# Transformer block: chunked delta-rule recurrence beside ALiBi attention, gated

A Trainium2 kernel in Tile, and a series of changes to it. Each change is traced through the code, then its result is given.

The kernel normalizes a 256 by 1024 input, transposes it on TensorE and splits activations and weights into high and low F32R parts, so that each projection is three matmuls per block accumulated in PSUM. `main` walks the projections, while the lanes `rw`, `att` and `nm` hold generators that `pump` advances between matmuls. The recurrence runs in four chunks of 64 tokens: `pair_phase` builds decayed keys and masked scores, `inverse_phase` inverts the triangular blocks, and `chunks_phase` carries the state from chunk to chunk. Attention, gates, up projections and the output projection with its norm follow. Tile generates every semaphore from the recorded reads and writes, and `after` and `one_group` add edges that fix only scheduling order.

## The inputs

The reference program's inputs, by name, type and shape:

~~~text
x: float32 [1, 256, 1024]
norm_pre: float32 [1, 1024]
norm_post: float32 [1, 1024]
w_in: float32 [1, 1024, 6272]
rw_mu: float32 [1, 1664]
rw_w0: float32 [1, 512]
rw_w_up: float32 [1, 64, 512]
rw_a0: float32 [1, 512]
rw_a_up: float32 [1, 64, 512]
rw_k_k: float32 [1, 512]
rw_k_a: float32 [1, 512]
rw_r_k: float32 [1, 512]
rw_ln_g: float32 [1, 512]
rw_ln_b: float32 [1, 512]
rw_vmix_down: float32 [0, 1024, 32]
rw_vmix_mu: float32 [0, 32]
rw_vmix_up: float32 [0, 32, 512]
rw_vmix0: float32 [0, 512]
w_up_att: float32 [1, 512, 1024]
w_up_rw: float32 [1, 512, 1024]
w_out: float32 [1, 1024, 1024]
~~~

## The kernel

This version passes the check below.

~~~python
from contextlib import ExitStack
import concourse.bass as bass
import concourse.tile as tile
from concourse import mybir
from concourse.masks import make_identity
from concourse._compat import with_exitstack
F32 = mybir.dt.float32
F32R = mybir.dt.float32r
BF16 = mybir.dt.bfloat16
AF = mybir.ActivationFunctionType
ALU = mybir.AluOpType
PSUM = bass.MemoryType.PSUM
DRAM = bass.MemoryType.DRAM
P = 128
T = 256
D = 1024
KD = D // P
NP = 4
C = 64
NCH = T // C
DECAY_SCALE = 0.6065306597126334
RMS_EPS = 1e-6
GN_EPS = 64e-5
BIG = 1e33
DMA_SLOTS, DMA_SLOTS2 = 9, 9
WBUFS = 4
WARM = 26
HP = 100000
HP_FROM = 5
R_ATT, R_SUB, R_CH = 0.32, 0.75, 0.62
NORM_SLOTS = 4
LORA_SLOTS = 4
LOOKAHEAD = 4
PV_NPRE, PV_MU, PV_W0, PV_A0, PV_KK, PV_KA, PV_RK, PV_LNG, PV_LNB = 0, 8, 21, 25, 29, 33, 37, 41, 45
PV_N = 49
@with_exitstack
def block_kernel(ctx: ExitStack, tc: tile.TileContext, x, wp, pv, lora, npost, out):
    nc = tc.nc
    const = ctx.enter_context(tc.tile_pool(name="const", bufs=1))
    wraw_p = ctx.enter_context(tc.tile_pool(name="wraw", bufs=4))
    whi_p = ctx.enter_context(tc.tile_pool(name="whi", bufs=WBUFS))
    wlo_p = ctx.enter_context(tc.tile_pool(name="wlo", bufs=WBUFS))
    tmp = ctx.enter_context(tc.tile_pool(name="tmp", bufs=2))
    ps_mm = ctx.enter_context(tc.tile_pool(name="ps_mm", bufs=3, space=PSUM))
    ps_sm = ctx.enter_context(tc.tile_pool(name="ps_sm", bufs=3, space=PSUM))
    ps_two = ctx.enter_context(tc.tile_pool(name="ps_two", bufs=1, space=PSUM))
    dram = ctx.enter_context(tc.tile_pool(name="dscratch", bufs=1, space=DRAM))
    def mmps():
        return ps_mm.tile([P, 512], F32, name="mmps")
    def smps():
        return ps_sm.tile([P, 512], F32, name="smps")
    def twops():
        return ps_two.tile([P, 2, 512], F32, name="twops")
    def ct(shape, name, dt=F32):
        return const.tile(shape, dt, name=name)
    def tt(shape, name, dt=F32, bufs=None):
        return tmp.tile(shape, dt, name=name, **({} if bufs is None else {"bufs": bufs}))
    def hp(on=True):
        return tc.high_priority(HP if on else 0)
    def tg():
        return tmp.tile([P, T], F32, name="gen", bufs=10)
    def p4(ps):
        return ps[:, 0:NP * C].rearrange("p (q n) -> p q n", q=NP)
    pvt = ct([P, PV_N], "pvt")
    nc.scalar.dma_start(out=pvt, in_=pv)
    nc.scalar.preload_act_table_set("sigmoid_and_others")
    xt = [tt([P, D], "slot") for _ in range(2)]
    for i in range(2):
        nc.sync.dma_start(out=xt[i], in_=x[i * P:(i + 1) * P, :])
    lor = ct([P, 2, 512], "gz")
    def pvc(off, j):
        return pvt[:, off + j:off + j + 1]
    ident = ct([P, P], "ident")
    make_identity(nc, ident)
    mhalf = ct([P, NP], "mhalf")
    nc.gpsimd.memset(mhalf, -0.5)
    wz = tt([P, P], "rk", bufs=1).bitcast(BF16)
    nc.vector.memset(wz, 0.0)
    wps = smps()
    for _ in range(WARM):
        nc.tensor.matmul(out=wps[:, 0:256], lhsT=wz[:, 0:P], rhs=wz, start=True, stop=True)
    ready = []
    issued = [0]
    last_split = []
    def split_tiles(b):
        if b >= wp.shape[0] - 4:
            return last_split.pop(0)
        return whi_p.tile([P, 1024], F32R, name="whi"), wlo_p.tile([P, 1024], F32R, name="wlo")
    def wfetch(halves=False):
        raw = wraw_p.tile([P, 1024], F32, name="wraw")
        for sl in (slice(0, 512), slice(512, 1024)) if halves else (slice(0, 1024),):
            nc.sync.dma_start(out=raw[:, sl], in_=wp[issued[0]][:, sl])
        issued[0] += 1
        return raw, *split_tiles(issued[0] - 1)
    def wsplit(w, a, b):
        raw, hi, lo = w
        cast = nc.scalar.copy(out=hi[:, a:b], in_=raw[:, a:b])
        nc.vector.tensor_tensor(out=lo[:, a:b], in0=raw[:, a:b], in1=hi[:, a:b], op=ALU.subtract)
        return cast
    def wblock():
        while len(ready) < LOOKAHEAD and issued[0] < wp.shape[0]:
            w = wfetch()
            with hp(issued[0] > HP_FROM):
                wsplit(w, 0, 1024)
            ready.append(w[1:])
        return ready.pop(0)
    def mm3(o, lh, ll, rh, rl, first, last):
        nc.tensor.matmul(out=o, lhsT=lh, rhs=rh, start=first, stop=False)
        nc.tensor.matmul(out=o, lhsT=lh, rhs=rl, start=False, stop=False)
        nc.tensor.matmul(out=o, lhsT=ll, rhs=rh, start=False, stop=last)
    hh = ct([P, KD, T], "hh", F32R)
    hl = ct([P, KD, T], "hl", F32R)
    ss = ct([P, 4], "ss")
    rs = ct([P, 2], "rs")
    sq = [tt([P, NCH, P], "ar").rearrange("p a b -> p (a b)") for _ in range(2)]
    first = [wfetch(halves=n == 0) for n in range(4)]
    started = [mmps() for _ in range(3)]
    ET = mybir.EngineType
    with tc.manual_schedule(engines={ET.Activation, ET.DVE, ET.PE, ET.Pool}):
        for i in range(2):
            nc.scalar.activation(out=sq[0], in_=xt[i][:, 0:512], func=AF.Square, scale=1.0 / 32, accum_out=ss[:, 2 * i:2 * i + 1])
            nc.vector.scalar_tensor_tensor(out=sq[1], in0=xt[i][:, 512:D], scalar=1.0 / D, in1=xt[i][:, 512:D], op0=ALU.mult, op1=ALU.mult,
                                           accum_out=ss[:, 2 * i + 1:2 * i + 2])
            r = rs[:, i:i + 1]
            nc.vector.tensor_scalar(out=r, in0=ss[:, 2 * i:2 * i + 1], scalar1=ss[:, 2 * i + 1:2 * i + 2], scalar2=RMS_EPS, op0=ALU.add, op1=ALU.add)
            normed = nc.gpsimd.tensor_tensor(out=r, in0=r, in1=mhalf[:, 0:1], op=ALU.pow)
        def x_scale(i, a, b, eng):
            if eng is nc.scalar:
                nc.scalar.activation(out=xt[i][:, a:b], in_=xt[i][:, a:b], func=AF.Identity, scale=rs[:, i:i + 1])
            else:
                eng.tensor_scalar(out=xt[i][:, a:b], in0=xt[i][:, a:b], scalar1=rs[:, i:i + 1], scalar2=None, op0=ALU.mult)
        x_scale(0, 0, 512, nc.vector)
        x_scale(0, 512, D, nc.scalar)
        x_scale(1, 0, 384, nc.vector)
        x_scale(1, 384, 768, nc.scalar)
        x_scale(1, 768, D, nc.vector)
        omu = ct([P, 13], "omu")
        nc.vector.tensor_scalar(out=omu, in0=pvt[:, PV_MU:PV_MU + 13], scalar1=-1.0, scalar2=1.0, op0=ALU.mult, op1=ALU.add)
        oka = ct([P, 4], "oka")
        nc.vector.tensor_scalar(out=oka, in0=pvt[:, PV_KA:PV_KA + 4], scalar1=-1.0, scalar2=1.0, op0=ALU.mult, op1=ALU.add)
        nkk = ct([P, 4], "nkk")
        nc.vector.tensor_scalar(out=nkk, in0=pvt[:, PV_KK:PV_KK + 4], scalar1=-1.0, scalar2=None, op0=ALU.mult)
        two = twops()
        banks = [two[:, 0], two[:, 1]] + [smps() for _ in range(3)]
        place = [(0, 0), (1, 0), (2, 0), (2, 1), (3, 0), (3, 1), (4, 0), (4, 1)]
        xps = [banks[b][:, h * T:(h + 1) * T] for b, h in place]
        def x_tr(i, j):
            nc.tensor.transpose(out=xps[j][:, i * P:(i + 1) * P], in_=xt[i][:, j * P:(j + 1) * P], identity=ident)
        def x_evac(j):
            nc.scalar.activation(out=hh[:, j, :], in_=xps[j], func=AF.Identity, scale=pvc(PV_NPRE, j))
            nc.vector.scalar_tensor_tensor(out=hl[:, j, :], in0=xps[j], scalar=pvc(PV_NPRE, j), in1=hh[:, j, :],
                                           op0=ALU.mult, op1=ALU.subtract)
        def mm_hi(n, k):
            ws = first[n][1][:, k * P:(k + 1) * P]
            nc.tensor.matmul(out=started[n][:, 0:T], lhsT=ws, rhs=hh[:, k, :], start=(k == 0), stop=False)
            nc.tensor.matmul(out=started[n][:, 0:T], lhsT=ws, rhs=hl[:, k, :], start=False, stop=False)
        def mm_lo(n):
            nc.vector.tensor_tensor(out=first[n][2], in0=first[n][0], in1=first[n][1], op=ALU.subtract)
            for k in range(KD):
                nc.tensor.matmul(out=started[n][:, 0:T], lhsT=first[n][2][:, k * P:(k + 1) * P], rhs=hh[:, k, :], start=False, stop=(k == KD - 1))
        for i in range(2):
            for j in range(KD):
                x_tr(i, j)
        nc.vector.tensor_copy(out=first[0][1][:, 0:512], in_=first[0][0][:, 0:512])
        for j in range(5):
            x_evac(j)
            mm_hi(0, j)
            if j == 1:
                nc.vector.tensor_copy(out=first[0][1][:, 512:D], in_=first[0][0][:, 512:D])
        nc.scalar.copy(out=first[1][1], in_=first[1][0])
        for j in range(5):
            mm_hi(1, j)
        for j in range(5, KD):
            x_evac(j)
            mm_hi(0, j)
            mm_hi(1, j)
        nc.scalar.copy(out=first[2][1], in_=first[2][0])
        mm_lo(0)
        for k in range(KD):
            mm_hi(2, k)
        mm_lo(1)
        mm_lo(2)
        split_3 = wsplit(first[3], 0, 1024)
    ready.append(first[3][1:])
    nc.sync.dma_start(out=lor, in_=lora.rearrange("r (n c) -> r n c", n=2))
    with tc.issue_after(normed.ins):
        onesb = ct([P, P], "onesb")
        nc.gpsimd.memset(onesb, 0.0)
        nc.gpsimd.memset(onesb[0:64, 0:64], 1.0)
        nc.gpsimd.memset(onesb[64:128, 64:128], 1.0)
        cent = ct([P, 64], "cent")
        for h in range(2):
            nc.gpsimd.tensor_scalar(out=cent[64 * h:64 * h + 64, :], in0=ident[64 * h:64 * h + 64, 64 * h:64 * h + 64],
                                    scalar1=1.0, scalar2=-1.0 / 64, op0=ALU.mult, op1=ALU.add)
        msk = ct([P, P], "msk")
        nc.gpsimd.memset(msk, 1.0)
        for h in range(2):
            nc.gpsimd.affine_select(out=msk[64 * h:64 * h + 64, 0:64], in_=msk[64 * h:64 * h + 64, 0:64], pattern=[[1, 64]],
                                    compare_op=ALU.is_gt, fill=0.0, base=0, channel_multiplier=-1)
            nc.gpsimd.affine_select(out=msk[64 * h:64 * h + 64, 64:128], in_=msk[64 * h:64 * h + 64, 64:128], pattern=[[1, 64]],
                                    compare_op=ALU.is_ge, fill=0.0, base=0, channel_multiplier=-1)
        rst = ct([P, T], "rst")
        nc.gpsimd.memset(rst, 1.0)
        nc.gpsimd.memset(rst.rearrange("p (c t) -> p c t", c=NCH)[:, :, 0:1], 0.0)
        dist = ct([P, T], "dist")
        nc.gpsimd.iota(dist, pattern=[[-1, T]], base=P, channel_multiplier=1, allow_small_or_imprecise_dtypes=True)
        nc.gpsimd.affine_select(out=dist, in_=dist, pattern=[[-1, T]], compare_op=ALU.is_ge, fill=BIG, base=P, channel_multiplier=1)
        qsc = ct([P, NP], "qsc")
        for h in range(8):
            nc.gpsimd.memset(qsc[64 * (h % 2):64 * (h % 2) + 64, h // 2:h // 2 + 1], -0.125 * 2.0 ** (h + 1))
    lanes = []
    def pump():
        for lane in lanes:
            lane.pump()
    def proj_tile():
        if started:
            return started.pop(0)[:, 0:T]
        hi, lo = wblock()
        ps = mmps()
        for k in range(KD):
            mm3(ps[:, 0:T], hi[:, k * P:(k + 1) * P], lo[:, k * P:(k + 1) * P], hh[:, k, :], hl[:, k, :], k == 0, k == KD - 1)
            if k in (2, 4, 7):
                pump()
        return ps[:, 0:T]
    def shift(ps, m, dst):
        with hp():
            nc.scalar.activation(out=dst, in_=ps, func=AF.Identity, scale=omu[:, m:m + 1])
            nc.vector.scalar_tensor_tensor(out=dst[:, 1:T], in0=ps[:, 0:T - 1], scalar=pvc(PV_MU, m), in1=dst[:, 1:T],
                                           op0=ALU.mult, op1=ALU.add)
    ARE = ct([P, NP, NCH, P], "ARE")
    ARO = ct([P, NP, NCH, P], "ARO")
    SCE = ct([P, NP, NCH, P], "SCE")
    SCO = ct([P, NP, NCH, P], "SCO")
    BK = ct([P, NP, NCH, 3 * C], "BK")
    BKt = ct([P, 3, 2, NP, C], "BKt")
    SVE = ct([P, NCH, NP, C], "SVE")
    SVO = ct([P, NCH, NP, C], "SVO")
    UVE = ct([P, NCH, NP, C], "UVE")
    UVO = ct([P, NCH, NP, C], "UVO")
    X64 = ct([P, NP, NCH, C], "X64")
    Gc = ct([P, NP, NCH, 1], "Gc")
    bonv = ct([P, NP, T], "bonv")
    nc.gpsimd.memset(BK[0:64, :, :, 2 * C:3 * C], 0.0)
    nc.gpsimd.memset(SVE[0:64, 0], 0.0)
    nc.gpsimd.memset(SVO[64:128, 0], 0.0)
    nc.gpsimd.memset(X64[32:64, :, :, 0:32], 0.0)
    nc.gpsimd.memset(X64[96:128, :, :, 0:32], 0.0)
    dn = dram.tile([64, 32, 32], F32, name="dn")
    wda = ct([P, T], "wda")
    lrs = ct([P, 2, 512], "yah", F32R)
    wax = ct([P, 2, 2, T], "yal", F32R)
    LH = (slice(0, 64), slice(64, 128))
    with tc.issue_after(split_3.ins):
        nc.scalar.copy(out=lrs, in_=lor)
    for n in range(2):
        nc.gpsimd.tensor_tensor(out=lrs[LH[1 - n], n], in0=lor[LH[1 - n], n], in1=lrs[LH[1 - n], n], op=ALU.subtract)
    sgs, aas = [], []
    sga, aaa = ct([P, NP, T], "qT"), ct([P, NP, T], "kT")
    def c4(ap):
        return ap.rearrange("p (c t) -> p c t", c=NCH)
    def wda_phase():
        ps = proj_tile()
        shift(ps, 12, wda)
        both = tt([P, 512], "ysb", bufs=1).rearrange("p (n t) -> p n t", n=2)
        nc.scalar.activation(out=both[LH[0], 0], in_=wda[LH[0]], func=AF.Tanh)
        nc.gpsimd.tensor_copy(out=both[LH[1], 1], in_=wda[LH[1]])
        for n in range(2):
            nc.sync.dma_start(out=both[LH[1 - n], n], in_=both[LH[n], n])
        nc.scalar.copy(out=wax[:, 0], in_=both)
        nc.vector.tensor_tensor(out=wax[:, 1], in0=both, in1=wax[:, 0], op=ALU.subtract)
    last_sig, last_soft = [], []
    def after(e, last):
        tc.add_manual_dep(e.ins, last[-1].ins.name, mybir.DependencyInfo(mybir.DependencyClass.NoSync, mybir.DependencyReason.DATA),
                          reason="table order")
    def one_group(mms):
        for m in mms[1:]:
            after(m, mms[:1])
    def lora_phase():
        for _ in range(LORA_SLOTS):
            yield
        for p in range(NP):
            pl = smps().rearrange("p (n t) -> p n t", n=2)
            fs = slice(p * P, (p + 1) * P)
            for n in range(2):
                for i in range(2):
                    nc.tensor.matmul(out=pl[:, n], lhsT=lrs[:, n, fs], rhs=wax[:, i, n], start=(i == 0), stop=(i == 1))
            for n, (dst, off, lst) in enumerate(((sga, PV_W0, sgs), (aaa, PV_A0, aas))):
                last_sig.append(nc.scalar.activation(out=dst[:, p, :], in_=pl[:, n], func=AF.Sigmoid, bias=pvc(off, p)))
                lst.append(dst[:, p, :])
            yield
    ks, rs_, vs = [None] * NP, [None] * NP, [None] * NP
    def k_phase(p):
        ps = proj_tile()
        k = tt([P, T], "k")
        shift(ps, 4 + p, k)
        ks[p] = k
    def r_phase(p):
        ps = proj_tile()
        r = tt([P, T], "r")
        shift(ps, p, r)
        rs_[p] = r
    def v_phase(p):
        ps = proj_tile()
        v = tt([P, T], "v")
        shift(ps, 8 + p, v)
        vs[p] = v
    def pair_phase(p):
        k2 = tg()
        nc.scalar.activation(out=k2, in_=ks[p], func=AF.Square, scale=pvc(PV_KK, p))
        cs = tg()
        nc.vector.tensor_tensor_scan(out=cs, data0=rst, data1=sgs[p], initial=0.0, op0=ALU.mult, op1=ALU.add)
        Gl = tt([P, NCH, C + 1], "Gl")
        nc.gpsimd.memset(Gl[:, :, 0:1], 1.0)
        after(nc.scalar.activation(out=Gl[:, :, 1:C + 1], in_=c4(cs), func=AF.Exp, scale=-DECAY_SCALE), last_sig)
        nc.scalar.activation(out=Gc[:, p], in_=c4(cs)[:, :, C - 1:C], func=AF.Exp, scale=-DECAY_SCALE)
        gi = tg()
        nc.scalar.activation(out=gi, in_=cs, func=AF.Exp, scale=DECAY_SCALE)
        yield
        mm = nc.tensor.matmul
        pn = smps()[:, 0:T]
        mm(out=pn, lhsT=onesb, rhs=k2, start=True, stop=True)
        kap = tg()
        nc.vector.scalar_tensor_tensor(out=kap, in0=ks[p], scalar=pvc(PV_KK, p), in1=aas[p], op0=ALU.mult, op1=ALU.mult)
        km = tg()
        nc.scalar.activation(out=km, in_=aas[p], func=AF.Identity, scale=pvc(PV_KA, p), bias=oka[:, p:p + 1])
        nc.vector.tensor_tensor(out=km, in0=km, in1=ks[p], op=ALU.mult)
        yield
        ar = tt([P, NCH, P], "ar")
        nc.vector.scalar_tensor_tensor(out=ar[:, :, 0:C], in0=c4(ks[p]), scalar=nkk[:, p:p + 1], in1=Gl[:, :, 0:C], op0=ALU.mult, op1=ALU.mult)
        nc.vector.tensor_tensor(out=ar[:, :, C:2 * C], in0=c4(rs_[p]), in1=Gl[:, :, 1:C + 1], op=ALU.mult)
        nc.sync.dma_start(out=ARE[0:64, p], in_=ar[0:64])
        nc.sync.dma_start(out=ARO[64:128, p], in_=ar[64:128])
        rn = tg()
        nc.vector.tensor_scalar(out=rn, in0=pn, scalar1=1e-24, scalar2=None, op0=ALU.max)
        nc.vector.reciprocal(out=rn, in_=rn)
        nc.gpsimd.tensor_tensor(out=rn, in0=rn, in1=gi, op=ALU.mult)
        yield
        nc.vector.tensor_tensor(out=BK[:, p, :, C:2 * C], in0=c4(km), in1=c4(gi), op=ALU.mult)
        nc.vector.tensor_tensor(out=BK[:, p, :, 0:C], in0=c4(kap), in1=c4(rn), op=ALU.mult)
        nc.sync.dma_start(out=BK[64:128, p, :, 2 * C:3 * C], in_=BK[64:128, p, :, 0:C])
        rk = tg()
        nc.vector.scalar_tensor_tensor(out=rk, in0=rs_[p], scalar=pvc(PV_RK, p), in1=km, op0=ALU.mult, op1=ALU.mult)
        yield
        pb = smps()
        mm(out=pb[:, 0:T], lhsT=onesb, rhs=rk, start=True, stop=True)
        bv = tg()
        nc.vector.tensor_tensor(out=bv, in0=pb[:, 0:T], in1=vs[p], op=ALU.mult)
        for h in range(2):
            nc.sync.dma_start(out=bonv[LH[p % 2], p // 2 * 2 + h, :], in_=bv[LH[h]])
        yield
        scs = twops().rearrange("p h (c n) -> p h c n", c=NCH)
        pvv = p4(smps())
        mms = []
        for c in range(NCH):
            for half in range(2):
                for h in (1, 0):
                    o = h ^ half
                    mms.append(mm(out=scs[LH[o], h, c, :], lhsT=BK[LH[h], p, c, C * (h + o):C * (h + o + 1)], rhs=ar[LH[h], c, :], start=True, stop=True))
        for c in range(NCH):
            mms.append(mm(out=pvv[64:128, c, :], lhsT=vs[p][0:64, c * C:(c + 1) * C], rhs=cent[0:64, :], start=True, stop=True))
            mms.append(mm(out=pvv[0:64, c, :], lhsT=vs[p][64:128, c * C:(c + 1) * C], rhs=cent[64:128, :], start=True, stop=True))
        one_group(mms)
        for sl, a, b in ((slice(64, 128), SVE, UVE), (slice(0, 64), SVO, UVO)):
            nc.scalar.copy(out=a[sl, :, p, :], in_=pvv[sl])
            nc.sync.dma_start(out=b[sl, :, p, :], in_=a[sl, :, p, :])
        for sc, kd, sct, kr in ((scs[:, 0], ARE, SCE, LH[1]), (scs[:, 1], ARO, SCO, LH[0])):
            nc.vector.tensor_tensor(out=sct[:, p], in0=sc, in1=msk.unsqueeze(1).broadcast_to([P, NCH, P]), op=ALU.mult)
            nc.sync.dma_start(out=kd[kr, p], in_=sct[kr, p])
            nc.gpsimd.memset(sct[kr, p], 0.0)
        for q in range(4):
            o = 32 * (q % 2)
            nc.sync.dma_start(out=dn[16 * q + 4 * p:16 * q + 4 * p + 4].rearrange("b s t -> s b t"),
                              in_=[SCE, SCO][q // 2][32 * q:32 * q + 32, p, :, o:o + 32])
        yield
    def bkt_phase(c):
        for p in range(NP):
            nc.scalar.activation(out=BK[:, p, c, :], in_=BK[:, p, c, :], func=AF.Identity, scale=Gc[:, p, c, :])
        for h in range(2):
            sl = slice(64 * h, 64 * h + 64)
            ps = p4(smps())
            for p in range(NP):
                nc.tensor.transpose(out=ps[:, p, :], in_=BK[sl, p, c, C * h:C * h + P], identity=ident[sl, sl])
            nc.scalar.copy(out=BKt[:, c, h], in_=ps)
    def inverse_phase():
        dx, dt_ = (dram.tile([64, 32, 32], F32, name=n) for n in ("dx", "dt"))
        tb = tt([P, 32, 32], "slot")[0:64]
        nc.gpsimd.memset(tb, 0.0)
        nc.gpsimd.memset(tb.rearrange("b s t -> b (s t)")[:, 0:1024:33], 1.0)
        fl = tt([P, 32, 32], "slot")[0:64]
        nc.gpsimd.dma_start(out=fl, in_=dn)
        for c in range(DMA_SLOTS):
            if c < NCH - 1:
                bkt_phase(c)
            yield
        yield R_SUB
        for s in range(31):
            n = 31 - s
            pr = tg()[0:64, 0:n * (s + 1)].rearrange("b (t j) -> b t j", j=s + 1)
            nc.vector.tensor_tensor(out=pr, in0=fl[:, s, s + 1:32].unsqueeze(2).broadcast_to([64, n, s + 1]),
                                    in1=tb[:, s, 0:s + 1].unsqueeze(1).broadcast_to([64, n, s + 1]), op=ALU.mult)
            nc.vector.tensor_tensor(out=tb[:, s + 1:32, 0:s + 1], in0=tb[:, s + 1:32, 0:s + 1], in1=pr, op=ALU.add)
            yield
        yield 1.0
        xb = tt([P, 32, 32], "slot")[0:64]
        nc.vector.tensor_copy(out=xb, in_=tb.rearrange("b t j -> b j t"))
        for dst, src in ((dx, xb), (dt_, tb)):
            nc.gpsimd.dma_start(out=dst, in_=src)
        for q in range(4):
            for src, o in ((dx, 0), (dt_, 32)) if q % 2 == 0 else ((dx, 32),):
                nc.gpsimd.dma_start(out=X64[32 * q:32 * q + 32, :, :, o:o + 32].rearrange("s p c t -> s (p c) t"),
                                    in_=src[16 * q:16 * q + 16].rearrange("b s t -> s b t"))
        for _ in range(DMA_SLOTS2):
            yield
        yps = smps().rearrange("p (q c n) -> p q c n", q=NP, c=NCH)
        for p in range(NP):
            for c in range(NCH):
                for r0 in (0, 64):
                    nc.tensor.matmul(out=yps[r0 + 32:r0 + 64, p, c, :], lhsT=[SCE, SCO][r0 // 64][r0:r0 + 32, p, c, 32:64], rhs=X64[r0:r0 + 32, p, c, 32:64],
                                     start=True, stop=True)
        ysb = tt([P, 512], "ysb", bufs=1).rearrange("p (q c n) -> p q c n", q=NP, c=NCH)
        nc.scalar.copy(out=ysb[32:64], in_=yps[32:64])
        nc.vector.tensor_copy(out=ysb[96:128], in_=yps[96:128])
        yield
        xps = smps().rearrange("p (q c n) -> p q c n", q=NP, c=NCH)
        one_group([nc.tensor.matmul(out=xps[r0:r0 + 32, p, c, :], lhsT=ysb[r0 + 32:r0 + 64, p, c, :],
                                    rhs=X64[r0 + 32:r0 + 64, p, c, 32:64], start=True, stop=True)
                   for p in range(NP) for c in range(NCH) for r0 in (64, 0)])
        nc.scalar.copy(out=X64[0:32, :, :, 32:64], in_=xps[0:32])
        nc.vector.tensor_copy(out=X64[64:96, :, :, 32:64], in_=xps[64:96])
        yield
    EV = (0, slice(0, 64), ARE, SVE, UVE, SCE)
    OD = (1, slice(64, 128), ARO, SVO, UVO, SCO)
    mm = nc.tensor.matmul
    def chunk_in(c):
        w = p4(smps())
        mms = [mm(out=w[fs, p, :], lhsT=AR[:, p, c, 0:C], rhs=SV[:, c, p, :], start=True, stop=True)
               for p in range(NP) for h, fs, AR, SV, UV, SC in (OD, EV)]
        wsb = p4(tg())
        nc.scalar.copy(out=wsb, in_=w)
        return wsb, mms
    def chunk_out(c, late=True):
        o = p4(smps())
        mms = []
        for p in range(NP):
            for n in range(2):
                for h, fs, AR, SV, UV, SC in (EV, OD) if late else (OD, EV):
                    a, b = ((AR, SV), (SC, UV))[n ^ (not late)]
                    mms.append(mm(out=o[fs, p, :], lhsT=a[:, p, c, C:2 * C], rhs=b[:, c, p, :], start=(n == 0), stop=(n == 1)))
        o2, osb = p4(tg()), p4(tg())
        nc.scalar.activation(out=o2, in_=o, func=AF.Square)
        nc.scalar.copy(out=osb, in_=o)
        nm.gens.append(norm_chunk(c, osb, o2))
        return mms
    def chunks_phase():
        wsb, mms = chunk_in(0)
        one_group(mms)
        yield R_CH
        for c in range(NCH):
            u = twops()
            uo = [p4(u[:, h]) for h in range(2)]
            one_group([mm(out=uo[h][fs, p, :], lhsT=X64[fs, p, c, :], rhs=wsb[fs, p, :], start=True, stop=True)
                       for p in range(NP) for h, fs, AR, SV, UV, SC in (EV, OD)])
            nc.scalar.copy(out=UVE[0:64, c], in_=uo[0][0:64])
            nc.vector.tensor_copy(out=UVO[64:128, c], in_=uo[1][64:128])
            dec = p4(tg())
            if c and c < NCH - 1:
                for h, fs, AR, SV, UV, SC in (EV, OD):
                    nc.gpsimd.tensor_tensor(out=dec[fs], in0=SV[fs, c], in1=Gc[fs, :, c, :].broadcast_to([64, NP, C]), op=ALU.mult)
            yield
            if c == NCH - 1:
                one_group(chunk_out(c, late=False))
                yield
                break
            s = p4(smps())
            one_group([mm(out=s[fs, p, :], lhsT=BKt[:, c, h, p, :], rhs=UV[:, c, p, :], start=True, stop=True)
                       for p in range(NP) for h, fs, AR, SV, UV, SC in (OD, EV)])
            for h, fs, AR, SV, UV, SC in (EV, OD):
                dst = SV[fs, c + 1]
                if c:
                    nc.vector.tensor_tensor(out=dst, in0=s[fs], in1=dec[fs], op=ALU.add)
                else:
                    nc.vector.tensor_copy(out=dst, in_=s[fs])
            yield
            wsb, mms = chunk_in(c + 1)
            one_group(mms + chunk_out(c))
            yield
    def norm_chunk(c, osb, o2):
        ts = slice(c * C, (c + 1) * C)
        rv = tt([P, NP], "rv")
        nc.vector.tensor_reduce(out=rv, in_=o2, op=ALU.add, axis=mybir.AxisListType.X)
        nc.vector.tensor_scalar(out=rv, in0=rv, scalar1=1.0 / 64, scalar2=GN_EPS, op0=ALU.mult, op1=ALU.add)
        nc.gpsimd.tensor_tensor(out=rv, in0=rv, in1=mhalf, op=ALU.pow)
        nc.vector.tensor_tensor(out=osb, in0=osb, in1=rv.unsqueeze(2).broadcast_to([P, NP, C]), op=ALU.mult)
        for _ in range(NORM_SLOTS):
            yield
        of = p4(smps())
        for a in range(2):
            nc.tensor.transpose(out=of[:, 2 * a:2 * a + 2, :], in_=osb[:, 2 * a:2 * a + 2, :], identity=ident)
        on = p4(tg())
        nc.vector.tensor_tensor(out=on, in0=of, in1=gzl[0][:, :, ts], op=ALU.mult)
        nc.vector.tensor_tensor(out=on, in0=on, in1=bonv[:, :, ts], op=ALU.add)
        split(on, yb[0][:, :, ts], yb[1][:, :, ts])
        yield
    qk = []
    vtk = ct([P, 2, 512], "vtk")
    yah = ct([P, NP, T], "yah", F32R)
    yal = ct([P, NP, T], "yal", F32R)
    def av_phase():
        pa = [mmps(), mmps()]
        for b in range(4):
            hi, lo = wblock()
            for i in range(2):
                for kk in range(2):
                    k = 2 * b + kk
                    ts = slice(i * P, (i + 1) * P)
                    wsl = slice(kk * 512, (kk + 1) * 512)
                    mm = [(hh, hi), (hl, hi), (hh, lo)]
                    if i or kk:
                        pump()
                    for n, (a, w) in enumerate(mm):
                        nc.tensor.matmul(out=pa[i], lhsT=a[:, k, ts], rhs=w[:, wsl], start=(k == 0 and n == 0), stop=(k == KD - 1 and n == 2))
            if b < 3:
                yield
        for i in range(2):
            with hp():
                nc.scalar.copy(out=vtk[:, i, :], in_=pa[i])
        yield
    att_o, att_all, gzl = {}, [], []
    lgs, pts = {}, {}
    def att_scores(p):
        qT, kT = qk
        s = twops()
        one_group([nc.tensor.matmul(out=s[:, i, c0:c0 + n], lhsT=qT[LH[i], p, q0:q0 + P], rhs=kT[LH[i], p, 0:n], start=True, stop=True)
                   for q0, n, c0 in ((0, P, 0), (P, T, P)) for i in (1, 0)])
        for i in range(2):
            h = 2 * p + i
            lg = tt([P, 384], "lg")
            mn = tt([P, 2], "mn", bufs=3)
            sl_ = 2.0 ** -(h + 1)
            nc.vector.tensor_tensor_reduce(out=lg[:, 0:P], in0=s[:, i, 0:P], in1=dist[:, P:T], scale=sl_, scalar=3e38,
                                           op0=ALU.add, op1=ALU.min, accum_out=mn[:, 0:1])
            nc.vector.tensor_tensor_reduce(out=lg[:, P:P + T], in0=s[:, i, P:P + T], in1=dist, scale=sl_, scalar=3e38,
                                           op0=ALU.add, op1=ALU.min, accum_out=mn[:, 1:2])
            l = tt([P, 2], "l", bufs=3)
            nc.scalar.activation(out=lg[:, 0:P], in_=lg[:, 0:P], func=AF.Exp, scale=-1.0, bias=mn[:, 0:1], accum_out=l[:, 0:1])
            nc.scalar.activation(out=lg[:, P:P + T], in_=lg[:, P:P + T], func=AF.Exp, scale=-1.0, bias=mn[:, 1:2], accum_out=l[:, 1:2])
            nc.vector.reciprocal(out=l, in_=l)
            nc.scalar.activation(out=lg[:, 0:P], in_=lg[:, 0:P], func=AF.Identity, scale=l[:, 0:1])
            last_soft[:] = [nc.scalar.activation(out=lg[:, P:P + T], in_=lg[:, P:P + T], func=AF.Identity, scale=l[:, 1:2])]
            lgs[h] = lg
    def att_transpose(p):
        for h in (2 * p, 2 * p + 1):
            tp = smps()
            for b in range(3):
                nc.tensor.transpose(out=tp[:, b * P:(b + 1) * P], in_=lgs[h][:, b * P:(b + 1) * P], identity=ident)
            pts[h] = tt([P, 384], "pt")
            nc.scalar.copy(out=pts[h], in_=tp[:, 0:384])
    def att_values(p):
        o = smps()
        one_group([nc.tensor.matmul(out=o[LH[i], t0:T], lhsT=vtk[:, b, p * P + i * 64:p * P + i * 64 + 64], rhs=pts[2 * p + i][:, c0:c0 + T - t0],
                                    start=(b == 0), stop=(b == 1)) for b, t0, c0 in ((0, 0, 0), (1, P, T)) for i in (1, 0)])
        if p == 0:
            att_all.append(ct([P, NP, T], "gz"))
        att_o[p] = att_all[0][:, p, :]
        nc.scalar.copy(out=att_o[p], in_=o[:, 0:T])
    def att_phase():
        for p in range(NP + 2):
            if 2 <= p:
                att_values(p - 2)
            yield
            if 1 <= p <= NP:
                att_transpose(p - 1)
            yield
            if p < NP:
                att_scores(p)
            yield
    def silu(ps, sg):
        with hp():
            after(nc.scalar.activation(out=sg, in_=ps, func=AF.Sigmoid), last_soft)
            nc.vector.tensor_tensor(out=sg, in0=ps, in1=sg, op=ALU.mult)
        return sg
    def split(src, hi, lo):
        nc.scalar.copy(out=hi, in_=src)
        nc.vector.tensor_tensor(out=lo, in0=src, in1=hi, op=ALU.subtract)
    uac = []
    yb, us = [], []
    def gate(dst):
        ps = proj_tile()
        with hp():
            nc.scalar.activation(out=dst, in_=ps, func=AF.Sigmoid)
    def up_pair(j0, yh, yl, done):
        hi, lo = wblock()
        for j in range(2):
            ps = mmps()[:, 0:T]
            for k in range(NP):
                ws = slice((j * NP + k) * P, (j * NP + k + 1) * P)
                mm3(ps, hi[:, ws], lo[:, ws], yh[:, k, :], yl[:, k, :], k == 0, k == NP - 1)
                if k == 1 or (k == 3 and j == 0):
                    pump()
            done(j0 + j, ps)
    def ua(j):
        return uac[j // NP][:, j % NP, :]
    grw = []
    def up_att_done(j, ps):
        with hp():
            nc.vector.tensor_tensor(out=ua(j), in0=ps, in1=ua(j), op=ALU.mult)
    def up_rw_done(j, ps):
        with hp():
            g = grw[0][:, j, :]
            nc.vector.tensor_tensor(out=g, in0=ps, in1=g, op=ALU.mult)
            nc.vector.tensor_tensor(out=g, in0=g, in1=ua(j), op=ALU.add)
            split(g, us[0][:, j, :], us[1][:, j, :])
    class Lane:
        def __init__(self):
            self.gens, self.rate, self.credit = [], 1.0, 0.0
        def pump(self):
            self.credit += self.rate
            while self.credit >= 1:
                self.credit -= 1
                self.step()
        def step(self):
            while self.gens:
                try:
                    r = next(self.gens[0])
                    if r is not None:
                        self.rate = r
                    return
                except StopIteration:
                    self.gens.pop(0)
        def drain(self):
            while self.gens:
                self.step()
    rw, att, nm = Lane(), Lane(), Lane()
    lanes += [rw, att]
    def main():
        wda_phase()
        rw.gens.append(lora_phase())
        yield
        for p in range(NP):
            k_phase(p)
            yield
            r_phase(p)
            yield
            v_phase(p)
            rw.gens.append(pair_phase(p))
            yield
        yield from av_phase()
        rw.drain()
        rw.gens += [inverse_phase(), chunks_phase()]
        qk.extend(ct([P, NP, T], n) for n in ("qT", "kT"))
        qT, kT = qk
        for p in range(NP):
            ps = proj_tile()
            with hp():
                nc.scalar.activation(out=qT[:, p, :], in_=ps, func=AF.Identity, scale=qsc[:, p:p + 1])
            yield
            ps = proj_tile()
            with hp():
                nc.scalar.copy(out=kT[:, p, :], in_=ps)
            if p == 0:
                att.rate = R_ATT
                att.gens.append(att_phase())
            yield
        zg = ct([P, 3, NP, T], "BK")
        for p in range(3 * NP):
            ps = proj_tile()
            with hp():
                nc.scalar.copy(out=zg[:, p // NP, p % NP, :], in_=ps)
            yield
        att.drain()
        for p in range(NP):
            z = silu(proj_tile(), tg())
            at = att_o[p]
            nc.vector.tensor_tensor(out=at, in0=at, in1=z, op=ALU.mult)
            split(at, yah[:, p, :], yal[:, p, :])
            yield
        grw.append(zg[:, 1:3].rearrange("p a c t -> p (a c) t"))
        gz = ct([P, NP, T], "gz")
        gzl.append(gz)
        for p in range(NP):
            z = tg()
            after(nc.scalar.activation(out=z, in_=zg[:, 0, p, :], func=AF.Sigmoid), last_soft)
            nc.vector.tensor_tensor(out=z, in0=zg[:, 0, p, :], in1=z, op=ALU.mult)
            nc.scalar.activation(out=gz[:, p, :], in_=z, func=AF.Identity, scale=pvc(PV_LNG, p))
            nc.vector.scalar_tensor_tensor(out=bonv[:, p, :], in0=bonv[:, p, :], scalar=pvc(PV_LNB, p), in1=z, op0=ALU.add, op1=ALU.mult)
        yb.extend([tt([P, NP, T], "slot", F32R) for _ in range(2)])
        lanes.append(nm)
        uac.extend([ct([P, NP, T], "qT"), ct([P, NP, T], "kT")])
        for j in range(0, KD, 2):
            for n in range(2):
                gate(ua(j + n))
                yield
            up_pair(j, yah, yal, up_att_done)
            after(nc.scalar.activation(out=grw[0][:, j:j + 2, :], in_=grw[0][:, j:j + 2, :], func=AF.Sigmoid), last_soft)
            yield
        rw.drain()
        nm.drain()
        us.extend([ct([P, KD, T], "ARE", F32R), ct([P, KD, T], "ARO", F32R)])
        for j in range(0, KD, 2):
            up_pair(j, yb[0], yb[1], up_rw_done)
            yield
    for _ in main():
        pass
    uh, ul = us
    res = [ct([P, D], "SVE"), ct([P, D], "SVO")]
    for i in range(2):
        nc.sync.dma_start(out=res[i], in_=x[i * P:(i + 1) * P, :])
    npo = ct([P, D], "X64")
    nc.gpsimd.dma_start(out=npo, in_=npost.partition_broadcast(P))
    yall = ct([P, 2, D], "SCE")
    lt = [ct([P, 2, D], n, F32R) for n in ("hh", "hl", "SCO")] + [ct([P, 1, D], n, F32R) for n in ("qT", "kT")]
    last_split.extend([(lt[0][:, 0], lt[2][:, 0]), (lt[0][:, 1], lt[2][:, 1]), (lt[1][:, 0], lt[3][:, 0]), (lt[1][:, 1], lt[4][:, 0])])
    sso = ct([P, 2, 3], "sso")
    def out_mm(ps, b, hi, lo, i, c0, n):
        ts = slice(i * P, (i + 1) * P)
        for kk in range(2):
            k = 2 * b + kk
            wsl = slice(kk * 512 + c0, kk * 512 + c0 + n)
            for m, (a, w) in enumerate([(uh, hi), (ul, hi), (uh, lo)]):
                nc.tensor.matmul(out=ps, lhsT=a[:, k, ts], rhs=w[:, wsl], start=(k == 0 and m == 0), stop=(k == KD - 1 and m == 2))
    def collect(ps, i, c0, n, s):
        junk = tt([P, 512], "ar")[:, 0:n]
        nc.scalar.activation(out=junk, in_=ps, func=AF.Square, accum_out=sso[:, i, s:s + 1])
        nc.vector.tensor_tensor(out=yall[:, i, c0:c0 + n], in0=ps, in1=npo[:, c0:c0 + n], op=ALU.mult)
    def finish(i, parts):
        r = tt([P, 2], "rfin")
        if parts == 3:
            nc.vector.tensor_tensor(out=sso[:, i, 0:1], in0=sso[:, i, 0:1], in1=sso[:, i, 1:2], op=ALU.add)
        nc.vector.tensor_scalar(out=r[:, 1:2], in0=sso[:, i, 0:1], scalar1=1.0 / D, scalar2=RMS_EPS, op0=ALU.mult, op1=ALU.add)
        r = r[:, 0:1], r[:, 1:2]
        nc.scalar.activation(out=r[0], in_=sso[:, i, parts - 1:parts], func=AF.Sqrt, scale=1.0 / D, bias=r[1])
        nc.vector.reciprocal(out=r[0], in_=r[0])
        for c0, n, eng in ((0, 512, nc.sync), (512, 256, nc.scalar), (768, 256, nc.sync)):
            cs_ = slice(c0, c0 + n)
            nc.vector.scalar_tensor_tensor(out=yall[:, i, cs_], in0=yall[:, i, cs_], scalar=r[0], in1=res[i][:, cs_], op0=ALU.mult, op1=ALU.add)
            eng.dma_start(out=out[i * P:(i + 1) * P, cs_], in_=yall[:, i, cs_])
    py = [mmps(), mmps()]
    for b in range(4):
        hi, lo = wblock()
        for i in range(2):
            out_mm(py[i], b, hi, lo, i, 0, 512)
    for i in range(2):
        collect(py[i], i, 0, 512, 0)
    blocks = [wblock() for _ in range(4)]
    ps = mmps()
    for b in range(4):
        out_mm(ps, b, *blocks[b], 0, 0, 512)
    collect(ps, 0, 512, 512, 1)
    finish(0, 2)
    for q in range(2):
        ps = mmps()[:, 0:T]
        for b in range(4):
            out_mm(ps, b, *blocks[b], 1, q * T, T)
        collect(ps, 1, 512 + q * T, T, 1 + q)
    finish(1, 3)
def pack(inputs):
    import numpy as np
    a = {k: np.asarray(v) for k, v in inputs.items()}
    w = a["w_in"][0].reshape(KD, P, -1)
    feat = lambda c0: w[:, :, c0:c0 + P].transpose(1, 0, 2).reshape(P, 1024)
    wide = lambda m, c0, b: m[2 * b:2 * b + 2, :, c0:c0 + 512].transpose(1, 0, 2).reshape(P, 1024)
    blocks = [feat(2048 + 1536)]
    for p in range(NP):
        for c0 in (2048 + 512, 2048, 2048 + 1024):
            blocks.append(feat(c0 + p * P))
    blocks += [wide(w, 1024, b) for b in range(4)]
    for p in range(NP):
        for c0 in (0, 512):
            blocks.append(feat(c0 + p * P))
    perm = np.arange(512).reshape(2, 2, 2, 64).transpose(0, 2, 1, 3).reshape(NP, P)
    blocks += [w[:, :, 3712 + f].transpose(1, 0, 2).reshape(P, 1024) for f in perm]
    blocks += [feat(c0 + p * P) for c0, n in ((5248, KD), (1536, NP)) for p in range(n)]
    ups = []
    for n, rows in (("w_up_att", np.arange(512).reshape(NP, P)), ("w_up_rw", perm)):
        u = a[n][0][rows].reshape(NP, P, KD, P)
        ups.append([u[:, :, j:j + 2].transpose(1, 2, 0, 3).reshape(P, 1024) for j in range(0, KD, 2)])
    for j in range(0, KD, 2):
        blocks += [feat(4224 + (j + n) * P) for n in range(2)]
        blocks.append(ups[0][j // 2])
    blocks += ups[1]
    wo = a["w_out"][0].reshape(KD, P, D)
    blocks += [wide(wo, n * 512, b) for n in range(2) for b in range(4)]
    wp = np.stack(blocks)
    cols = [a[n][0].reshape(-1, P) for n in ("norm_pre", "rw_mu", "rw_w0", "rw_a0", "rw_k_k", "rw_k_a", "rw_r_k")]
    cols += [a[n][0].reshape(-1)[perm] for n in ("rw_ln_g", "rw_ln_b")]
    pv = np.concatenate(cols, axis=0).T
    return {
        "x": a["x"][0],
        "wp": wp,
        "pv": np.ascontiguousarray(pv),
        "lora": np.concatenate([np.tile(a[n][0], (2, 1)) for n in ("rw_w_up", "rw_a_up")], axis=1),
        "npost": a["norm_post"][0],
    }
def kernel(**inputs):
    import concourse.bacc as _bacc
    from concourse.bass_utils import run_bass_kernel_spmd as _run
    nc = _bacc.Bacc("TRN2", target_bir_lowering=False, num_devices=1)
    arrays, args = {}, []
    for name, a in pack(inputs).items():
        arrays[f"in_{name}_dram"] = a
        args.append(nc.dram_tensor(f"in_{name}_dram", a.shape, mybir.dt.from_np(a.dtype), kind="ExternalInput").ap())
    out = nc.dram_tensor("out_0_dram", (T, D), F32, kind="ExternalOutput").ap()
    with tile.TileContext(nc) as tc:
        block_kernel(tc, *args, out)
    r = _run(nc, [arrays], core_ids=[0])
    return r.results[0]["out_0_dram"].reshape(1, T, D)
~~~

## The check

Each version is built for the chip and then run in the instruction-level simulator with its race detector on. The run must end, and the outputs must be finite and agree with the reference within bounds. A version can fail by a data race (a PSUM bank conflict among them), a semaphore race, a deadlock, NaN or inf, wrong values, a read of memory that it has not written, or a refusal by the build. The simulator fills memory that was never written with NaN and refuses most reads of bytes that still belong to an earlier tile. Tile gives a tile its slot at its first write; tiles of one tag take their slots in the order in which the code first writes them, while other ready work may be reordered; a deadlock over slots is found when the kernel is built.

## Change 1, to the kernel above

~~~diff
--- before.py
+++ after.py
@@ -316,27 +316,21 @@
         gi = tg()
         nc.scalar.activation(out=gi, in_=cs, func=AF.Exp, scale=DECAY_SCALE)
         yield
-        mm = nc.tensor.matmul
-        pn = smps()[:, 0:T]
-        mm(out=pn, lhsT=onesb, rhs=k2, start=True, stop=True)
         kap = tg()
-        nc.vector.scalar_tensor_tensor(out=kap, in0=ks[p], scalar=pvc(PV_KK, p), in1=aas[p], op0=ALU.mult, op1=ALU.mult)
+        nc.scalar.activation(out=kap, in_=ks[p], func=AF.Identity, scale=pvc(PV_KK, p))
         km = tg()
         nc.scalar.activation(out=km, in_=aas[p], func=AF.Identity, scale=pvc(PV_KA, p), bias=oka[:, p:p + 1])
         nc.vector.tensor_tensor(out=km, in0=km, in1=ks[p], op=ALU.mult)
         yield
         ar = tt([P, NCH, P], "ar")
-        nc.vector.scalar_tensor_tensor(out=ar[:, :, 0:C], in0=c4(ks[p]), scalar=nkk[:, p:p + 1], in1=Gl[:, :, 0:C], op0=ALU.mult, op1=ALU.mult)
+        nc.vector.scalar_tensor_tensor(out=ar[:, :, 0:C], in0=c4(kap), scalar=-1.0, in1=Gl[:, :, 0:C], op0=ALU.mult, op1=ALU.mult)
         nc.vector.tensor_tensor(out=ar[:, :, C:2 * C], in0=c4(rs_[p]), in1=Gl[:, :, 1:C + 1], op=ALU.mult)
         nc.sync.dma_start(out=ARE[0:64, p], in_=ar[0:64])
         nc.sync.dma_start(out=ARO[64:128, p], in_=ar[64:128])
-        rn = tg()
-        nc.vector.tensor_scalar(out=rn, in0=pn, scalar1=1e-24, scalar2=None, op0=ALU.max)
-        nc.vector.reciprocal(out=rn, in_=rn)
-        nc.gpsimd.tensor_tensor(out=rn, in0=rn, in1=gi, op=ALU.mult)
         yield
         nc.vector.tensor_tensor(out=BK[:, p, :, C:2 * C], in0=c4(km), in1=c4(gi), op=ALU.mult)
-        nc.vector.tensor_tensor(out=BK[:, p, :, 0:C], in0=c4(kap), in1=c4(rn), op=ALU.mult)
+        nc.vector.tensor_tensor(out=kap, in0=kap, in1=aas[p], op=ALU.mult)
+        nc.vector.tensor_tensor(out=BK[:, p, :, 0:C], in0=c4(kap), in1=c4(gi), op=ALU.mult)
         nc.sync.dma_start(out=BK[64:128, p, :, 2 * C:3 * C], in_=BK[64:128, p, :, 0:C])
         rk = tg()
         nc.vector.scalar_tensor_tensor(out=rk, in0=rs_[p], scalar=pvc(PV_RK, p), in1=km, op0=ALU.mult, op1=ALU.mult)
~~~

The change drops the `onesb` matmul into `pn` and the `rn` tile, builds `kap` on ScalarE without `aas[p]`, takes `ar[:, :, 0:C]` from it, and multiplies in `aas[p]` afterwards. Two things are to be checked: whether `mm` in `pair_phase` is bound wherever it is called, and whether `BK[:, p, :, 0:C]` carries the scaling by squared norm that the reference applies.

The line `mm = nc.tensor.matmul` leaves `pair_phase`, which now assigns `mm` nowhere, so its calls for `pb`, `scs` and `pvv` resolve to the `mm = nc.tensor.matmul` that `block_kernel` executes below `OD`. That line runs before `for _ in main()` steps a lane, so the name is bound.

`kap` is `ks[p]` times its `PV_KK` column, `ar[:, :, 0:C]` is `-kap` with decay, and `BK[:, p, :, 0:C]` is `kap` times `aas[p]` and `gi`. Let n be the sum of a head's 64 squares of `kap`, a the sigmoid in `aas`, and w the decay, between 0.545 and 1. The two operands multiply the state along each key by w − a·n. The reference divides by n and leaves w − a. Elements of order one give n near 64, and above a·n = 2 each such step enlarges the state.

`chunks_phase` compounds this over 256 tokens into the `smps` tile `o`. `nc.scalar.activation(out=o2, in_=o, func=AF.Square)` leaves fp32 once an element passes 1.8e19, which a mean growth of 1.19 per token reaches. The squares become inf.

Verdict: it produces NaN or inf.

Result: the version produced NaN or inf.

~~~text
NonfiniteError: dt.float32@smps_2327_set:[[512, 128], [1, 256]]_acted has 12570 nonfinite elements, 38.360595703125%
~~~

## Change 2, to the kernel above

~~~diff
--- before.py
+++ after.py
@@ -422,9 +422,11 @@
         nc.vector.tensor_copy(out=ysb[96:128], in_=yps[96:128])
         yield
         xps = smps().rearrange("p (q c n) -> p q c n", q=NP, c=NCH)
-        one_group([nc.tensor.matmul(out=xps[r0:r0 + 32, p, c, :], lhsT=ysb[r0 + 32:r0 + 64, p, c, :],
-                                    rhs=X64[r0 + 32:r0 + 64, p, c, 32:64], start=True, stop=True)
-                   for p in range(NP) for c in range(NCH) for r0 in (64, 0)])
+        for p in range(NP):
+            for c in range(NCH):
+                for r0 in (0, 64):
+                    nc.tensor.matmul(out=xps[r0:r0 + 32, p, c, :], lhsT=ysb[r0 + 32:r0 + 64, p, c, :],
+                                     rhs=X64[r0 + 32:r0 + 64, p, c, 32:64], start=True, stop=True)
         nc.scalar.copy(out=X64[0:32, :, :, 32:64], in_=xps[0:32])
         nc.vector.tensor_copy(out=X64[64:96, :, :, 32:64], in_=xps[64:96])
         yield
@@ -438,14 +440,14 @@
         wsb = p4(tg())
         nc.scalar.copy(out=wsb, in_=w)
         return wsb, mms
-    def chunk_out(c, late=True):
+    def chunk_out(c):
         o = p4(smps())
         mms = []
         for p in range(NP):
-            for n in range(2):
-                for h, fs, AR, SV, UV, SC in (EV, OD) if late else (OD, EV):
-                    a, b = ((AR, SV), (SC, UV))[n ^ (not late)]
-                    mms.append(mm(out=o[fs, p, :], lhsT=a[:, p, c, C:2 * C], rhs=b[:, c, p, :], start=(n == 0), stop=(n == 1)))
+            for h, fs, AR, SV, UV, SC in (EV, OD):
+                mms.append(mm(out=o[fs, p, :], lhsT=AR[:, p, c, C:2 * C], rhs=SV[:, c, p, :], start=True, stop=False))
+            for h, fs, AR, SV, UV, SC in (EV, OD):
+                mms.append(mm(out=o[fs, p, :], lhsT=SC[:, p, c, C:2 * C], rhs=UV[:, c, p, :], start=False, stop=True))
         o2, osb = p4(tg()), p4(tg())
         nc.scalar.activation(out=o2, in_=o, func=AF.Square)
         nc.scalar.copy(out=osb, in_=o)
@@ -468,7 +470,7 @@
                     nc.gpsimd.tensor_tensor(out=dec[fs], in0=SV[fs, c], in1=Gc[fs, :, c, :].broadcast_to([64, NP, C]), op=ALU.mult)
             yield
             if c == NCH - 1:
-                one_group(chunk_out(c, late=False))
+                one_group(chunk_out(c))
                 yield
                 break
             s = p4(smps())
~~~

The change issues the `xps` matmuls as plain loops without `one_group`, and gives `chunk_out` one fixed order for all chunks, the `AR`/`SV` product before the `SC`/`UV` product. Two things are to be checked: whether each `start=True` into `o` leaves every unfinished sum in its bank and quadrants intact, and whether the `xps` matmuls read `ysb` and `X64` only after their writes.

`o` is one `smps` tile of 512 fp32 columns, which is one 2 KiB bank. `EV` writes partitions 0 to 63 and `OD` 64 to 127, so their quadrants are disjoint. The Trainium skill's page "PSUM — Partial Sum Buffer" says that a starting matmul clears written-bits, not data, over the bank and the quadrants it writes. For each `p` the two starts come first and the two `start=False` matmuls follow on the same columns. Tile keeps accesses to one bank of a tile in code order, so the start for `p + 1` clears bits only after both sums of `p` are finished.

Each `xps` matmul has `start=True, stop=True`, and the results fill disjoint columns in quadrants 0 and 2. They read `ysb[32:64]`, written by ScalarE, `ysb[96:128]`, written by VectorE, and `X64[32:64]` and `X64[96:128]` at columns 32 to 63, written by the DMAs from `dx`. Tile records these writes and makes each matmul wait for its own. `one_group` only placed later matmuls behind the first, so no operand depended on it.

Verdict: it passes the check.

Result: the version passed the check.

## Change 3, on top of change 2

~~~diff
--- before.py
+++ after.py
@@ -240,7 +240,6 @@
     X64 = ct([P, NP, NCH, C], "X64")
     Gc = ct([P, NP, NCH, 1], "Gc")
     bonv = ct([P, NP, T], "bonv")
-    nc.gpsimd.memset(BK[0:64, :, :, 2 * C:3 * C], 0.0)
     nc.gpsimd.memset(SVE[0:64, 0], 0.0)
     nc.gpsimd.memset(SVO[64:128, 0], 0.0)
     nc.gpsimd.memset(X64[32:64, :, :, 0:32], 0.0)
@@ -470,7 +469,7 @@
                     nc.gpsimd.tensor_tensor(out=dec[fs], in0=SV[fs, c], in1=Gc[fs, :, c, :].broadcast_to([64, NP, C]), op=ALU.mult)
             yield
             if c == NCH - 1:
-                one_group(chunk_out(c))
+                chunk_out(c)
                 yield
                 break
             s = p4(smps())
~~~

The change removes the memset of `BK[0:64, :, :, 2 * C:3 * C]` and calls `chunk_out` for the last chunk without the `one_group` edges. Two things are to be checked: whether each pair of matmuls into `o` starts and accumulates in order without those edges, and whether every element of `BK` that `bkt_phase` reads has been written before.

In `chunk_out` each `p` issues two matmuls with `start=True` and then two with `start=False`, `EV` on partitions 0 to 63 and `OD` on 64 to 127. All sixteen write the one bank of `o`, where Tile keeps code order, and the Trainium skill's page "TensorE: Matmul & The Clock Gate" says that matmuls start and complete in program order. `one_group` only tied the rest to the first, so every pair still starts before it accumulates.

`BK` has three column blocks of 64. `pair_phase` writes columns 0 to 63 and 64 to 127 on all 128 partitions, and a DMA writes columns 128 to 191 on partitions 64 to 127 only. The removed memset was the writer of `BK[0:64, :, :, 2 * C:3 * C]`.

`bkt_phase(0)` begins with an activation whose input is `BK[:, p, c, :]`, all 128 partitions by 192 columns, so at `p = 0` it reads 64 partitions by 64 columns that were never written. The transposes for `h = 0` take only columns 0 to 127, so a chip's result would be unharmed; the simulator's rule is broken.

Verdict: it reads memory that it has not written, or goes out of bounds.

Result: the version read memory that it had not written, or went out of bounds.

~~~text
RuntimeError: Attempt to read data for sbuf tensor BK_325 (id: 44) accessed memory that's partially uninitialized
~~~

## Change 4, on top of change 2

~~~diff
--- before.py
+++ after.py
@@ -240,7 +240,6 @@
     X64 = ct([P, NP, NCH, C], "X64")
     Gc = ct([P, NP, NCH, 1], "Gc")
     bonv = ct([P, NP, T], "bonv")
-    nc.gpsimd.memset(BK[0:64, :, :, 2 * C:3 * C], 0.0)
     nc.gpsimd.memset(SVE[0:64, 0], 0.0)
     nc.gpsimd.memset(SVO[64:128, 0], 0.0)
     nc.gpsimd.memset(X64[32:64, :, :, 0:32], 0.0)
@@ -281,10 +280,9 @@
         for p in range(NP):
             pl = smps().rearrange("p (n t) -> p n t", n=2)
             fs = slice(p * P, (p + 1) * P)
-            for n in range(2):
+            for n, (dst, off, lst) in enumerate(((sga, PV_W0, sgs), (aaa, PV_A0, aas))):
                 for i in range(2):
                     nc.tensor.matmul(out=pl[:, n], lhsT=lrs[:, n, fs], rhs=wax[:, i, n], start=(i == 0), stop=(i == 1))
-            for n, (dst, off, lst) in enumerate(((sga, PV_W0, sgs), (aaa, PV_A0, aas))):
                 last_sig.append(nc.scalar.activation(out=dst[:, p, :], in_=pl[:, n], func=AF.Sigmoid, bias=pvc(off, p)))
                 lst.append(dst[:, p, :])
             yield
@@ -312,7 +310,7 @@
         Gl = tt([P, NCH, C + 1], "Gl")
         nc.gpsimd.memset(Gl[:, :, 0:1], 1.0)
         after(nc.scalar.activation(out=Gl[:, :, 1:C + 1], in_=c4(cs), func=AF.Exp, scale=-DECAY_SCALE), last_sig)
-        nc.scalar.activation(out=Gc[:, p], in_=c4(cs)[:, :, C - 1:C], func=AF.Exp, scale=-DECAY_SCALE)
+        nc.gpsimd.tensor_copy(out=Gc[:, p], in_=Gl[:, :, C:C + 1])
         gi = tg()
         nc.scalar.activation(out=gi, in_=cs, func=AF.Exp, scale=DECAY_SCALE)
         yield
@@ -330,17 +328,15 @@
         nc.vector.tensor_tensor(out=ar[:, :, C:2 * C], in0=c4(rs_[p]), in1=Gl[:, :, 1:C + 1], op=ALU.mult)
         nc.sync.dma_start(out=ARE[0:64, p], in_=ar[0:64])
         nc.sync.dma_start(out=ARO[64:128, p], in_=ar[64:128])
-        rn = tg()
-        nc.vector.tensor_scalar(out=rn, in0=pn, scalar1=1e-24, scalar2=None, op0=ALU.max)
-        nc.vector.reciprocal(out=rn, in_=rn)
-        nc.gpsimd.tensor_tensor(out=rn, in0=rn, in1=gi, op=ALU.mult)
         yield
         nc.vector.tensor_tensor(out=BK[:, p, :, C:2 * C], in0=c4(km), in1=c4(gi), op=ALU.mult)
-        nc.vector.tensor_tensor(out=BK[:, p, :, 0:C], in0=c4(kap), in1=c4(rn), op=ALU.mult)
+        nc.vector.tensor_tensor(out=kap, in0=kap, in1=aas[p], op=ALU.mult)
+        nc.vector.tensor_tensor(out=BK[:, p, :, 0:C], in0=c4(kap), in1=c4(gi), op=ALU.mult)
         nc.sync.dma_start(out=BK[64:128, p, :, 2 * C:3 * C], in_=BK[64:128, p, :, 0:C])
         rk = tg()
         nc.vector.scalar_tensor_tensor(out=rk, in0=rs_[p], scalar=pvc(PV_RK, p), in1=km, op0=ALU.mult, op1=ALU.mult)
         yield
+        mm = nc.tensor.matmul
         pb = smps()
         mm(out=pb[:, 0:T], lhsT=onesb, rhs=rk, start=True, stop=True)
         bv = tg()
@@ -470,7 +466,7 @@
                     nc.gpsimd.tensor_tensor(out=dec[fs], in0=SV[fs, c], in1=Gc[fs, :, c, :].broadcast_to([64, NP, C]), op=ALU.mult)
             yield
             if c == NCH - 1:
-                one_group(chunk_out(c))
+                chunk_out(c)
                 yield
                 break
             s = p4(smps())
~~~

The change drops a `BK` memset, the `rn` steps and the last `one_group`, interleaves matmuls and sigmoids in `lora_phase`, copies `Gc` from `Gl`, and multiplies `kap` by `aas[p]` before `BK` takes it. Two things are to be checked: whether `BK[0:64, :, :, 2 * C:3 * C]` is written before any read, and whether `BK[:, p, :, 0:C]` keeps the reference's factors of `aas[p]` and the norm.

`pair_phase` writes `BK` columns 0 to 63 and 64 to 127 on every partition, and its DMA writes columns 128 to 191 on partitions 64 to 127. With the memset gone, partitions 0 to 63 of that third block have no writer. In the first of the `DMA_SLOTS`, `inverse_phase` calls `bkt_phase(0)`, whose activation takes `in_=BK[:, p, c, :]`, 128 partitions by 192 columns. At `p = 0` it reads 64 partitions by 64 columns of unwritten memory.

`kap` already contains `aas[p]` from its `scalar_tensor_tensor`, so the new in-place product gives the square of `aas[p]`, and `gi` without `rn` leaves out the division by the squared norm. That is a second fault, in the values. It already enters the scores in `pair_phase` and the substitution in `inverse_phase`, but values are compared only after the run, and the squares in `chunk_out` come behind a state that needs the `BKt` that `bkt_phase(0)` makes, so the uninitialized read is likely met first.

`Gl[:, :, C:C + 1]` is the same exponential as before for `Gc`, and the `lora_phase` halves use separate columns. The transposes never take the unwritten block, so on a chip only the wrong `BK` values would do harm.

Verdict: it reads memory that it has not written, or goes out of bounds.

Result: the version read memory that it had not written, or went out of bounds.

~~~text
RuntimeError: Attempt to read data for sbuf tensor BK_325 (id: 44) accessed memory that's partially uninitialized
~~~
